# A change to a kernel

A Trainium2 kernel in Tile. Each change is traced through the code before it is run; then its result is given, and at the end why.

## The inputs

From the reference program:

~~~python
D_MODEL = 1024
BATCH = 1
SEQ = 256
DEPTH = 1
MEM_LEN = 256
D_CONV = D_MODEL
CONV_KERNEL = 31
D_SHORT = D_MODEL
SHORT_KERNEL = 3
D_POOL = D_MODEL
POOL_WINDOWS = (2, 4, 8, 16)
N_POOL_GROUPS = 4
POOL_GROUP = D_POOL // N_POOL_GROUPS
N_BRANCHES = 3
D_IN_PROJ = 2 * D_CONV + 3 * D_SHORT + D_POOL + N_BRANCHES * D_MODEL
N_XHEADS = 4
XHEAD_DIM = D_MODEL // N_XHEADS
N_EXPERTS = 32
TOP_K = 4
D_EXPERT = D_MODEL
SWIGLU_LIMIT = 7.0
SWIGLU_ALPHA = 1.702
EXPERT_BLOCK = 128
DEEPNORM_ALPHA = float((2 * DEPTH) ** 0.25)
DEEPNORM_BETA = float((8 * DEPTH) ** -0.25)
LN_EPS = 1e-5
kernel_name = "hybrid_conv_pool_xattn_moe_deepnorm"
~~~

The reference program's inputs, by name, type and shape:

~~~text
x: float32 [1, 256, 1024]
mem: float32 [1, 256, 1024]
mem_ln_g: float32 [1024]
mem_ln_b: float32 [1024]
w_in: float32 [1, 1024, 9216]
b_in: float32 [1, 9216]
conv_a_w: float32 [1, 31, 1024]
conv_a_b: float32 [1, 1024]
ln_a_g: float32 [1, 1024]
ln_a_b: float32 [1, 1024]
w_a_out: float32 [1, 1024, 1024]
b_a_out: float32 [1, 1024]
conv_b_w: float32 [1, 3, 1024]
w_b_out: float32 [1, 1024, 1024]
pool_w: float32 [1, 4, 256, 256]
pool_scale: float32 [1, 1024]
w_mix_out: float32 [1, 1024, 1024]
ln1_g: float32 [1, 1024]
ln1_b: float32 [1, 1024]
w_xq: float32 [1, 1024, 1024]
w_xk: float32 [1, 1024, 1024]
w_xv: float32 [1, 1024, 1024]
w_xo: float32 [1, 1024, 1024]
ln2_g: float32 [1, 1024]
ln2_b: float32 [1, 1024]
router_w: float32 [1, 1024, 32]
router_b: float32 [1, 32]
w_gu: float32 [1, 32, 1024, 2048]
b_gu: float32 [1, 32, 2048]
w_down: float32 [1, 32, 1024, 1024]
b_down: float32 [1, 32, 1024]
ln3_g: float32 [1, 1024]
ln3_b: float32 [1, 1024]
~~~

## The kernel

This version passes the check below. Parts that the changes do not touch are left out, as marked.

~~~python
from contextlib import ExitStack
from collections import deque
import numpy as np
import concourse.bass as bass
import concourse.tile as tile
from concourse import mybir
from concourse.bass import ds
from concourse._compat import with_exitstack
FP = mybir.dt.float32
FR = mybir.dt.float32r
BF = mybir.dt.bfloat16
I32 = mybir.dt.int32
AF = mybir.ActivationFunctionType
OP = mybir.AluOpType
AX = mybir.AxisListType.X
PSUM = bass.MemoryType.PSUM
D = 1024
T = 256
NE = 32
TAPS = 31
CAP = 64
ALPHA = float(2.0 ** 0.25)
EPS = 1e-5
LIMIT = 7.0
SWISH = 1.702
WINS = (2, 4, 8, 16)
PC = {}
_n = 0
for _name, _w in (("b_in", 72), ("conv_a", 8 * TAPS), ("conv_a_b", 8), ("ln_a_g", 8), ("ln_a_b", 8),
                  ("b_a_out", 8), ("conv_b", 24), ("pool_scale", 8), ("inv", 64), ("mem_g", 8), ("mem_b", 8),
                  ("ln2_g", 8), ("ln2_b", 8), ("router", 256), ("router_b", 32), ("b_gu", 512)):
    PC[_name] = _n
    _n += _w
NPAR = _n
NPAR1 = PC["router"]
NATIVE_IN = ()
POOL_AFTER = (3, 6)
def dense_order():
# ... lines 39 to 42 left out
    for i in range(8):
        o += [("in", 24 + i), ("in", 32 + i), ("in", 16 + i)]
        if i in POOL_AFTER:
            o.append(("pool", POOL_AFTER.index(i)))
    o += [("xv", (kp, 0)) for kp in range(4)]
    for i in range(8):
        o += [("b_out", i), ("in", 56 + i), ("in", 64 + i)]
    o += [("in", 48 + i) for i in range(8)]
    o += [("xk", i) for i in range(8)]
    o += [("a_out", i) for i in range(8)]
    o += [("mix", (kp, h)) for h in range(2) for kp in range(4)]
    o += [("xv", (kp, 1)) for kp in range(4)]
    o += [("xq", i) for i in range(8)]
    o += [("xo", (0, 0)), ("xo", (0, 1)), ("xo", (1, 0)), ("xo", (1, 1)),
          ("xo", (2, 0)), ("xo", (3, 0)), ("xo", (2, 1)), ("xo", (3, 1))]
    return o
ORDER = dense_order()
NU = len(ORDER)
NATIVE = {u for u, (k, a) in enumerate(ORDER) if k in ("xk", "xv") or (k == "in" and a in NATIVE_IN)}
RA, RE, RB = 5, 4, 12
UW = 2048
NR = RA + RE + RB
NW = NE * 12
RING_AT = tuple(range(28, 28 + 4 * 2 * RA, 4)) + tuple(range(106, 106 + 3 * 2 * RE, 3))
SLACK = 4
AHEAD = 4
ASLACK = 0
EARLY_BG = True
MEM_AT = 8
class Paced:
    def __init__(self, engine, clock, key):
        self._e, self._c, self._k = engine, clock, key
    def __getattr__(self, name):
        f = getattr(self._e, name)
        def call(*args, **kw):
            o = kw.get("out", args[0] if args else None)
            n = 1
            for x in o.shape[1:]:
                n *= x
            if self._k == "pe":
                rate = n / 2400.0
                if name == "transpose":
                    t = rate * 2
                else:
                    t = rate if args[1].dtype == FR else 4 * rate
            elif self._k == "act":
                t = 0.2 + n / 1400.0
            else:
                src = kw.get("in_", args[1] if len(args) > 1 else None)
                if name in ("bn_stats", "tensor_reduce"):
                    n = 1
                    for x in src.shape[1:]:
                        n *= x
                fast = name in ("tensor_scalar", "tensor_copy")
                t = 0.13 + n * (0.00052 if fast else 0.00104)
            self._c[self._k] += t
            return f(*args, **kw)
        return call
@with_exitstack
def trunk(ctx, tc, xT, xn, mem, wd, wm, bdn, par, rows, out, upto=None):
    nc = tc.nc
    clock = {"pe": 6.0, "dve": 4.0, "act": 4.0, "step": 0, "hold": 0}
    POOL, SP = nc.gpsimd, nc.sync
    PE, DVE, ACT = (Paced(e, clock, k) for e, k in ((nc.tensor, "pe"), (nc.vector, "dve"), (nc.scalar, "act")))
    ctx.enter_context(tc.manual_schedule())
    perm = ctx.enter_context(tc.tile_pool(name="perm", bufs=1))
    ringA = ctx.enter_context(tc.tile_pool(name="ringA", bufs=1))
    dense = ExitStack()
    early = ExitStack()
    ep = early.enter_context(tc.tile_pool(name="early", bufs=1, side="right"))
    bp = dense.enter_context(tc.tile_pool(name="big", bufs=1))
    big = {k: None for k in range(9)}
    dp = dense.enter_context(tc.tile_pool(name="dense", bufs=1))
    pp = dense.enter_context(tc.tile_pool(name="dpsum", bufs=1, space=PSUM))
    def slot(k, shape, dt, name):
        return bp.tile(shape, dt, name=name, tag=f"b{k}")
    raw, whi, wlo = {}, {}, {}
    LOOK = 2
    def load(u):
        raw[u] = dp.tile([128, D], FP, name="raw", tag="raw", bufs=3)
        SP.dma_start(out=raw[u], in_=wd[u])
    x_lo = slot(0, [128, 8, T], FR, "x_lo")
    aconv = slot(1, [128, 8, T], FP, "aconv")
    bu_hi = slot(2, [128, 8, T], FR, "bu_hi")
    K = slot(3, [128, 8, T], FP, "K")
    pool1 = slot(4, [128, 2, 4, T], FR, "pool1")
    x_hi = slot(5, [128, 8, T], FR, "x_hi")
    bu_lo = slot(6, [128, 8, T], FR, "bu_lo")
    pool0 = slot(7, [128, 2, 4, T], FR, "pool0")
    pooled = [pool0, pool1]
    memT = slot(8, [128, 8, T], FP, "memT")
    x_raw = ep.tile([128, 8, T], FP, name="x_raw", tag="x_raw")
    cprod = ep.tile([128, 8, T], FP, name="cprod")
# ... lines 136 to 141 left out
    pt = perm.tile([128, NPAR], FP, name="par")
    SP.dma_start(out=pt[:, :NPAR1], in_=par[:, :NPAR1])
    load(2)
    memn = ep.tile([128, 2, D], FP, name="memn", tag="e1")
    def mem_load():
        SP.dma_start(out=memn, in_=mem.rearrange("(c p) d -> p c d", p=128))
    def pc(name, j, n=1):
        return pt[:, PC[name] + j:PC[name] + j + n]
    jp = dp.tile([128, 128], I32, name="jp", tag="z5")
    POOL.iota(jp, pattern=[[1, 128]], base=0, channel_multiplier=-1)
    ident = perm.tile([128, 128], FP, name="ident")
    DVE.tensor_scalar(ident, jp, 0.0, None, op0=OP.is_equal)
    ones = perm.tile([128, 128], FP, name="ones")
    DVE.memset(ones, 1.0 / D)
    dummy = perm.tile([128, 1], FP, name="dummy")
    eps = perm.tile([128, 1], FP, name="eps")
    DVE.memset(eps, EPS)
    onesb = perm.tile([128, 128], BF, name="onesb")
    DVE.memset(onesb, 1.0)
    below = perm.tile([128, 128], BF, name="below")
    DVE.tensor_scalar(below, jp, 0.0, None, op0=OP.is_gt)
    slots = perm.tile([128, CAP], FP, name="slots")
    POOL.iota(slots, pattern=[[1, CAP]], base=1, channel_multiplier=0, allow_small_or_imprecise_dtypes=True)
    def split(hi, lo, src):
        ACT.activation(hi, src, AF.Copy)
        DVE.tensor_tensor(lo, src, hi, op=OP.subtract)
    pend = []
    def split_late(hi, lo, src):
        pend.append(lambda: split(hi, lo, src))
    def run_pend():
        while pend:
            pend.pop(0)()
    def split_raw(u):
        if u in NATIVE:
            return
        whi[u] = dp.tile([128, D], FR, name="whi", tag="whi", bufs=3)
        wlo[u] = dp.tile([128, D], FR, name="wlo", tag="wlo", bufs=3)
        split(whi[u], wlo[u], raw[u])
    def tmp(name, dt=FP, w=T):
        return dp.tile([128, w], dt, name=name, tag="t1", bufs=6)
    def pd(name="pd"):
        return pp.tile([128, 512], FP, name=name, tag="pd", bufs=5)
    def ptile(name="pt"):
        return pp.tile([128, 512], FP, name=name, tag="pt", bufs=3)
    def mm_ch(u, hi, lo, rw):
        p = pd()[:, :T]
        if u in NATIVE:
            w = raw[u].rearrange("p (k c) -> p k c", k=8)
            for k in range(8):
                PE.matmul(p, w[:, k, :], rw[:, k, :], start=(k == 0), stop=(k == 7))
        else:
            h = whi[u].rearrange("p (k c) -> p k c", k=8)
            l = wlo[u].rearrange("p (k c) -> p k c", k=8)
            for k in range(8):
                PE.matmul(p, h[:, k, :], hi[:, k, :], start=(k == 0), stop=False)
                PE.matmul(p, h[:, k, :], lo[:, k, :], start=False, stop=False)
                PE.matmul(p, l[:, k, :], hi[:, k, :], start=False, stop=(k == 7))
        return p
    def mm_tok(u, acc, hi, lo, rw, kp, first, last):
        for c in range(2):
            for k in range(2):
# ... lines 203 to 206 left out
                if u in NATIVE:
                    PE.matmul(acc[c], rw[:, kk, ts], raw[u][:, ws], start=s, stop=e)
                else:
                    PE.matmul(acc[c], hi[:, kk, ts], whi[u][:, ws], start=s, stop=False)
                    PE.matmul(acc[c], hi[:, kk, ts], wlo[u][:, ws], start=False, stop=False)
                    PE.matmul(acc[c], lo[:, kk, ts], whi[u][:, ws], start=False, stop=e)
    bg = deque()
    later = {}
    def run_bg(limit):
        while urgent and clock["dve"] < limit:
            urgent.popleft()()
        while clock["dve"] < limit and conv_step():
            pass
        while bg and clock["dve"] < limit and clock["step"] >= clock["hold"]:
            fn, hold = bg.popleft()
            fn()
            if hold:
                clock["hold"] = clock["step"] + hold
    def flush_bg():
        while conv_step():
            pass
        while bg:
            bg.popleft()[0]()
    def bgadd(fn, hold=0):
        bg.append((fn, hold))
    def at(key, fn):
        later.setdefault(key, []).append(fn)
    def ln_rows(pool, j, **kw):
        r = pool.tile([128, 2, D], FP, name=f"rows{j}", **kw)
        for a in range(2):
            POOL.dma_start(out=r[:, a, :], in_=rows[2 * j + a:2 * j + a + 1, :].to_broadcast([128, D]))
        return r
    def ln_tiles(n):
        st = perm.tile([128, 2, 2, 6], FP, name=f"st{n}", tag="ln_st")
        mv = perm.tile([128, 2, 2], FP, name=f"mv{n}", tag="ln_mv")
        rs = perm.tile([128, 3, 2], FP, name=f"rs{n}", tag="ln_rs")
        return st, mv, rs
    def ln_part(t, c, h, st):
        DVE.bn_stats(out=st[:, c, h, :], in_=t[:, c, h * 512:(h + 1) * 512])
    def ln_scale(c, st, mv, rs, shift):
        c0, c1 = (c, c + 1) if c is not None else (0, 2)
        for k in range(c0, c1):
            DVE.bn_aggr(out=mv[:, k, :], in_=st[:, k])
        ACT.activation(rs[:, 0, c0:c1], mv[:, c0:c1, 1], AF.Sqrt, bias=eps)
        DVE.reciprocal(rs[:, 1, c0:c1], rs[:, 0, c0:c1])
        if shift:
            DVE.scalar_tensor_tensor(rs[:, 2, c0:c1], mv[:, c0:c1, 0], -1.0, rs[:, 1, c0:c1],
                                     op0=OP.mult, op1=OP.mult)
    def ln_apply(o, t, c, mv, rs, g, b):
        DVE.scalar_tensor_tensor(t[:, c, :], t[:, c, :], mv[:, c, 0:1], g, op0=OP.subtract, op1=OP.mult)
        DVE.scalar_tensor_tensor(o[:, c, :], t[:, c, :], rs[:, 1, c:c + 1], b, op0=OP.mult, op1=OP.add)
    def ln_unit(o, t, c, mv, rs, act):
        if act:
            ACT.activation(o[:, c, :], t[:, c, :], AF.Identity, scale=rs[:, 1, c:c + 1], bias=rs[:, 2, c:c + 1])
        else:
            DVE.tensor_scalar(o[:, c, :], t[:, c, :], mv[:, c, 0:1], rs[:, 1, c:c + 1],
                              op0=OP.subtract, op1=OP.mult)
    def transposed(src, evac):
        for j in range(4):
            p = ptile("tr").rearrange("p (d t) -> p d t", d=2)
            for c in range(2):
                for d in range(2):
                    k = 2 * j + d
                    PE.transpose(p[:, d, c * 128:(c + 1) * 128], src[:, c, k * 128:(k + 1) * 128], ident)
            evac(j, p)
    def mem_norm():
        st, mv, rs = ln_tiles(0)
        for c in range(2):
            for h in range(2):
                ln_part(memn, c, h, st)
        ln_scale(None, st, mv, rs, True)
        for c in range(2):
            ln_unit(memn, memn, c, mv, rs, True)
    def mem_transpose():
        def ev(j, p):
            for d in range(2):
                k = 2 * j + d
                ACT.activation(memT[:, k, :], p[:, d, :], AF.Identity, scale=pc("mem_g", k), bias=pc("mem_b", k))
        transposed(memn, ev)
    upad = [ep.tile([128, TAPS - 1 + T], FP, name=f"u{i}") for i in range(8)]
    for i in range(8):
        POOL.memset(upad[i][:, :TAPS - 1], 0.0)
    prods = {"n": 0}
    def conv_first(i):
        for j in (i, i + 1):
            ACT.activation(aconv[:, j, :], upad[j][:, 0:T], AF.Identity, bias=pc("conv_a_b", j),
                           scale=pc("conv_a", j * TAPS))
    def conv_prod(i, k):
        n = prods["n"]
        prods["n"] += 1
        if n == 0:
            prods["buf"] = [cprod, ep.tile([128, 8, T], FP, name="cprod", tag="x_raw")]
        n %= 8
        t = prods["buf"][n // 4][:, 2 * (n % 4):2 * (n % 4) + 2, :]
        for j in range(2):
            ACT.activation(t[:, j, :], upad[i + j][:, k:k + T], AF.Identity, scale=pc("conv_a", (i + j) * TAPS + k))
        prods[i, k] = t
    def conv_tap(i, k):
        if (i, k) in prods:
            a = aconv[:, i:i + 2, :]
            DVE.tensor_tensor(a, a, prods.pop((i, k)), op=OP.add)
            return
        for j in (i, i + 1):
            a = aconv[:, j, :]
            DVE.scalar_tensor_tensor(a, upad[j][:, k:k + T], pc("conv_a", j * TAPS + k), a, op0=OP.mult, op1=OP.add)
    ready, active, plan = deque(), deque(), deque()
    def conv_pair(i):
        ready.append((i, deque(range(TAPS))))
    def conv_plan():
        while len(active) < 2 and ready:
            active.append(ready.popleft())
        if active:
# ... lines 319 to 327 left out
    def conv_step():
        while len(plan) <= AHEAD and (active or ready):
            conv_plan()
        if not plan:
            return False
        i, k = plan.popleft()
        if k:
            conv_tap(i, k)
        if k == TAPS - 1:
            conv_sum(i)
        return True
    an_hi = an_lo = None
    csum = {}
    def conv_sum(i):
        if i == 0:
            csum["s"] = perm.tile([128, T], FP, name="csum", tag="lgT")
            DVE.tensor_tensor(csum["s"], aconv[:, 0], aconv[:, 1], op=OP.add)
        else:
            for j in range(2):
                DVE.tensor_tensor(csum["s"], csum["s"], aconv[:, i + j], op=OP.add)
    def ln_a():
# ... lines 349 to 353 left out
        def red(src):
            box["p"] = ptile("mean")[:, :T]
            PE.matmul(box["p"], ones, src(), start=True, stop=True)
        def center():
            for h in range(2):
                s = slice(4 * h, 4 * h + 4)
                DVE.tensor_tensor(aconv[:, s], aconv[:, s], box["p"][:, None, :].to_broadcast([128, 4, T]),
                                  op=OP.subtract)
                ACT.activation(sq[:, s], aconv[:, s], AF.Square)
        def tree():
            DVE.tensor_tensor(sq[:, 0:2], sq[:, 0:2], sq[:, 2:4], op=OP.add)
            DVE.tensor_tensor(sq[:, 4:6], sq[:, 4:6], sq[:, 6:8], op=OP.add)
            DVE.tensor_tensor(sq[:, 0:2], sq[:, 0:2], sq[:, 4:6], op=OP.add)
            DVE.tensor_tensor(sq[:, 0], sq[:, 0], sq[:, 1], op=OP.add)
        def fin():
            std = tmp("std")
            ACT.activation(std, box["p"], AF.Sqrt, bias=eps)
            DVE.reciprocal(std, std)
            box["r"] = std
        def quarter(h):
            s = slice(2 * h, 2 * h + 2)
            DVE.tensor_tensor(aconv[:, s], aconv[:, s], box["r"][:, None, :].to_broadcast([128, 2, T]), op=OP.mult)
            for i in range(2 * h, 2 * h + 2):
                ACT.activation(sq[:, i, :], aconv[:, i, :], AF.Sigmoid, bias=pc("ln_a_b", i), scale=pc("ln_a_g", i))
                DVE.tensor_scalar(aconv[:, i, :], aconv[:, i, :], pc("ln_a_g", i), pc("ln_a_b", i),
                                  op0=OP.mult, op1=OP.add)
        def finish(h):
            s = slice(2 * h, 2 * h + 2)
            DVE.tensor_tensor(aconv[:, s], aconv[:, s], sq[:, s], op=OP.mult)
            split(an_hi[:, s], an_lo[:, s], aconv[:, s])
        bgadd(lambda: red(lambda: csum["s"]))
        bgadd(center)
        bgadd(tree, 1)
        bgadd(lambda: red(lambda: sq[:, 0]))
        bgadd(fin)
        bgadd(lambda: quarter(0))
        for h in range(1, 4):
            bgadd(lambda h=h: quarter(h))
            bgadd(lambda h=h: finish(h - 1))
        bgadd(lambda: finish(3))
    PADW = 16
    wpad = [dp.tile([128, 2, PADW + T], FP, name=f"wp{i}", tag=f"z{i}") for i in (0, 1, 2, 5)]
# ... lines 396 to 399 left out
    def flush_urgent():
        while urgent:
            urgent.popleft()()
    def pool_in(c, p):
        g, j = divmod(c, 2)
        cur = wpad[3 * (g % 2)]
        ACT.activation(cur[:, j, PADW:], p, AF.Identity, bias=pc("b_in", 40 + c))
        if j == 0:
            return
# ... lines 409 to 411 left out
        def grow(k, n):
            src, dst = box["src"], wpad[1 + n % 2]
            DVE.tensor_tensor(dst[:, :, PADW:], src[:, :, PADW:], src[:, :, PADW - k:PADW - k + T], op=OP.add)
            box["src"] = dst
        def fin():
            src = box["src"]
            pf = box["pf"] = dp.tile([128, 2, T], FP, name="pf", tag="z4")
            DVE.scalar_tensor_tensor(pf, src[:, :, PADW:], 1.0 / win, cur[:, :, PADW:], op0=OP.mult, op1=OP.subtract)
            inv = pc("inv", g * 16, win)
            DVE.tensor_tensor(pf[:, :, :win], src[:, :, PADW:PADW + win],
                              inv[:, None, :].to_broadcast([128, 2, win]), op=OP.mult)
            DVE.tensor_tensor(pf[:, :, :win], pf[:, :, :win], cur[:, :, PADW:PADW + win], op=OP.subtract)
        def out():
            l = (g % 2) * 2
            split(pooled[g // 2][:, 0, l:l + 2], pooled[g // 2][:, 1, l:l + 2], box["pf"])
        k, n = 1, 0
        while k < win:
            urgent.append(lambda k=k, n=n: grow(k, n))
            k, n = 2 * k, n + 1
        urgent.append(fin)
        urgent.append(out)
    def mm_pool(u, h):
# ... lines 434 to 436 left out
        for j in range(4):
            p = pd()[:, :T]
            for k in range(2):
                s = (j // 2) * 2 + k
                PE.matmul(p, wh[:, j, k], pooled[h][:, 0, s], start=(k == 0), stop=False)
                PE.matmul(p, wh[:, j, k], pooled[h][:, 1, s], start=False, stop=False)
                PE.matmul(p, wl[:, j, k], pooled[h][:, 0, s], start=False, stop=(k == 1))
            c = 4 * h + j
            ACT.activation(m[:, c, :], p, AF.Identity, scale=pc("pool_scale", c))
    cpt = dp.tile([128, 2, 2 + T], FP, name="cp", tag="z3")
    POOL.memset(cpt[:, :, :2], 0.0)
    hold = {}
    def ev_gate_c(i, p):
        t = tmp("gc")
        ACT.activation(t, p, AF.Identity, bias=pc("b_in", 24 + i))
        hold["gc"] = t
    def ev_v(i, p):
        cv = cpt[:, i % 2, :]
        DVE.scalar_tensor_tensor(cv[:, 2:], p, pc("b_in", 32 + i), hold["gc"], op0=OP.add, op1=OP.mult)
        t = tmp("c3")
        w = lambda k: pc("conv_b", i * 3 + k)
        ACT.activation(t, cv[:, 0:T], AF.Identity, scale=w(0))
        DVE.scalar_tensor_tensor(t, cv[:, 1:1 + T], w(1), t, op0=OP.mult, op1=OP.add)
        DVE.scalar_tensor_tensor(t, cv[:, 2:2 + T], w(2), t, op0=OP.mult, op1=OP.add)
        hold["c3"] = t
    def ev_gate_b(i, p):
        t = tmp("bu")
        DVE.scalar_tensor_tensor(t, p, pc("b_in", 16 + i), hold["c3"], op0=OP.add, op1=OP.mult)
        split_late(bu_hi[:, i, :], bu_lo[:, i, :], t)
    state = {}
    def ev_q(i, p):
        h, j = divmod(i, 2)
        if j == 0:
            state["q", h] = dp.tile([128, 2, T], FP, name="q", tag=f"z{h % 2}")
        ACT.activation(state["q", h][:, j, :], p, AF.Copy, scale=1.0 / 16.0)
    def scores(h):
        q = state["q", h]
        sp = ptile("sc").rearrange("p (c m) -> p c m", c=2)
        for c in range(2):
            for kd in range(2):
                PE.matmul(sp[:, c, :], q[:, kd, c * 128:(c + 1) * 128], K[:, 2 * h + kd, :],
                          start=(kd == 0), stop=(kd == 1))
        mx = dp.tile([128, 4], FP, name="mx", tag="mx", bufs=2)
        DVE.tensor_reduce(out=mx[:, 0:2], in_=sp, axis=AX, op=OP.max, negate=True)
        pr = dp.tile([128, 2, T], FP, name="pr", tag=f"z{2 + h % 2}")
        for c in range(2):
            ACT.activation(pr[:, c, :], sp[:, c, :], AF.Exp, bias=mx[:, c:c + 1], accum_out=mx[:, 2 + c:3 + c])
        DVE.reciprocal(mx[:, 2:4], mx[:, 2:4])
        for c in range(2):
            DVE.tensor_scalar(pr[:, c, :], pr[:, c, :], mx[:, 2 + c:3 + c], None, op0=OP.mult)
        state["pr", h] = pr
    def prob_t(h):
        p = ptile("prT").rearrange("p (m t) -> p m t", m=2)
        for mc in range(2):
            for c in range(2):
                PE.transpose(p[:, mc, c * 128:(c + 1) * 128], state["pr", h][:, c, mc * 128:(mc + 1) * 128], ident)
        t = dp.tile([128, 2, T], FP, name="prTs", tag=f"z{4 + h % 2}")
        ACT.activation(t, p, AF.Copy)
        state["prT", h] = t
    def pv(h):
        t = state["prT", h]
        p = ptile("pv").rearrange("p (d t) -> p d t", d=2)
        for d in range(2):
            c0 = h * 256 + d * 128
            for mc in range(2):
                PE.matmul(p[:, d, :], state["V"][:, mc, c0:c0 + 128], t[:, mc, :], start=(mc == 0), stop=(mc == 1))
        split(state["o_hi"][:, 2 * h:2 * h + 2, :], state["o_lo"][:, 2 * h:2 * h + 2, :], p)
# ... lines 504 to 506 left out
    def router_fold():
        wb = tmp("wb").rearrange("p (k e) -> p k e", k=8)
        sh3 = [128, 8, NE]
        sw = tmp("sw")[:, :2 * NE].rearrange("p (a e) -> p a e", a=2)
        DVE.tensor_tensor(wb, rw, pc("ln2_b", 0, 8)[:, :, None].to_broadcast(sh3), op=OP.mult)
        DVE.tensor_tensor(rw, rw, pc("ln2_g", 0, 8)[:, :, None].to_broadcast(sh3), op=OP.mult)
        for a, src in enumerate((rw, wb)):
            DVE.tensor_reduce(out=sw[:, a, :], in_=src.rearrange("p k e -> p e k"), axis=AX, op=OP.add)
        state["sw"] = sw
    def router_sums():
        p = ptile("sw")[:, :2 * NE].rearrange("p (a e) -> p a e", a=2)
        PE.matmul(p, ones, state["sw"], start=True, stop=True)
        DVE.tensor_scalar(swg[:, 0, :], p[:, 0, :], float(D), None, op0=OP.mult)
        DVE.scalar_tensor_tensor(swg[:, 1, :], p[:, 1, :], float(D), pc("router_b", 0, NE), op0=OP.mult, op1=OP.add)
    def router_half(h):
        x1 = state["x1"]
        if h == 0:
            state["lp"] = ptile("lgT")
        rT = {}
        for j in (2 * h, 2 * h + 1):
            p = pd("tr").rearrange("p (d t) -> p d t", d=2)
            for d in range(2):
                for c in range(2):
                    k = 2 * j + d
                    PE.transpose(p[:, d, c * 128:(c + 1) * 128], x1[:, c, k * 128:(k + 1) * 128], ident)
            rT[j] = dp.tile([128, 2, T], FP, name="rT", tag=f"z{j}")
            ACT.activation(rT[j][:, 0], p[:, 0], AF.Copy)
            if h == 1:
                ln_part(x1, j - 2, 1, state["ln"][0])
            DVE.tensor_copy(out=rT[j][:, 1], in_=p[:, 1])
        for k in range(4 * h, 4 * h + 4):
            PE.matmul(state["lp"][:NE, :T], rw[:, k, :], rT[k // 2][:, k % 2], start=(k == 0), stop=(k == 7))
    def residual(base, acc, h, c):
        s = slice(h * 512, (h + 1) * 512)
        DVE.scalar_tensor_tensor(base[:, c, s], base[:, c, s], ALPHA, acc[c], op0=OP.mult, op1=OP.add)
    ring = {}
    pools = {"ra": ringA}
    def ring_place(n):
        k = n % NR
        p, k = ("ra", k) if k < RA else ("re", k - RA) if k < RA + RE else ("rb", k - RA - RE)
        return pools[p], f"{p}{k}"
    def ring_load(n, pool, tag, parts=1):
        ring[n] = pool.tile([128, UW], FP, name="ring", tag=tag)
        w = UW // parts
        return [lambda i=i: SP.dma_start(out=ring[n][:, i * w:(i + 1) * w], in_=wm[n, :, i * w:(i + 1) * w])
                for i in range(parts)]
    def sigm(p, arg, o):
        ACT.activation(o, p, AF.Sigmoid, bias=pc("b_in", arg))
        return o
    def evac(u, kind, arg, p):
        if kind == "in":
            if arg < 8:
                state["pa"] = p
            elif arg < 16:
                i = arg - 8
                sg = sigm(p, arg, tmp("sg"))
                DVE.scalar_tensor_tensor(upad[i][:, TAPS - 1:], state["pa"], pc("b_in", i), sg,
                                         op0=OP.add, op1=OP.mult)
                if i % 2 == 1:
                    conv_pair(i - 1)
                    if i == 7:
                        ln_a()
            elif arg < 24:
                ev_gate_b(arg - 16, p)
            elif arg < 32:
                ev_gate_c(arg - 24, p)
            elif arg < 40:
                ev_v(arg - 32, p)
            elif arg < 48:
                pool_in(arg - 40, p)
            elif arg < 56:
                sigm(p, arg, state["sa"][:, arg - 48, :])
            elif arg < 64:
                sg = sigm(p, arg, tmp("sb"))
                DVE.tensor_tensor(sg, state["yb"], sg, op=OP.mult)
                state["t"] = sg
            else:
                i = arg - 64
                sg = sigm(p, arg, tmp("sc"))
                DVE.tensor_tensor(m[:, i, :], m[:, i, :], sg, op=OP.mult)
                DVE.tensor_tensor(m[:, i, :], m[:, i, :], state["t"], op=OP.add)
        elif kind == "xk":
            ACT.activation(K[:, arg, :], p, AF.Copy)
        elif kind == "b_out":
            state["yb"] = p
        elif kind == "a_out":
            t = tmp("ya")
            DVE.scalar_tensor_tensor(t, p, pc("b_a_out", arg), state["sa"][:, arg, :], op0=OP.add, op1=OP.mult)
            DVE.tensor_tensor(m[:, arg, :], m[:, arg, :], t, op=OP.add)
            split_late(state["m_hi"][:, arg, :], state["m_lo"][:, arg, :], m[:, arg, :])
        elif kind == "xq":
            ev_q(arg, p)
    operand = {"in": lambda: (x_hi, x_lo, x_raw), "xk": lambda: (None, None, memT),
               "b_out": lambda: (bu_hi, bu_lo, None), "a_out": lambda: (an_hi, an_lo, None),
               "xq": lambda: (state["x1_hi"], state["x1_lo"], None)}
    def step(u):
        kind, arg = ORDER[u]
        clock["step"] = u
        if u + LOOK + 1 < NU:
            load(u + LOOK + 1)
        if u + LOOK < NU:
            split_raw(u + LOOK)
        run_pend()
# ... lines 610 to 616 left out
        elif kind == "pool":
            mm_pool(u, arg)
        else:
            kp, h = arg
            if kp == 0:
                state["acc", h] = [pd("acc") for _ in range(2)]
            acc = state["acc", h]
            if kind == "xv":
                if arg == (0, 0):
                    state["V"] = slot(4, [128, 2, D], FP, "V")
                mm_tok(u, acc, None, None, memT, kp, kp == 0, kp == 3)
                if kp == 3:
                    for c in range(2):
                        ACT.activation(state["V"][:, c, h * 512:(h + 1) * 512], acc[c], AF.Copy)
            else:
                hi, lo = (state["m_hi"], state["m_lo"]) if kind == "mix" else (state["o_hi"], state["o_lo"])
                mm_tok(u, acc, hi, lo, None, kp, kp == 0, kp == 3)
                if kp == 3:
                    if h == 0:
                        state["ln"] = ln_tiles(1 if kind == "mix" else 2)
                    for c in range(2):
                        residual(state["x1"], acc, h, c)
                    if kind == "mix" or h == 0:
                        for c in range(2):
                            ln_part(state["x1"], c, h, state["ln"][0])
        clock["dve"] = max(clock["dve"], clock["pe"] - 3.0)
        clock["act"] = max(clock["act"], clock["pe"] - 3.0)
        for f in later.pop(("post", u), []):
            f()
        run_bg(clock["pe"] + SLACK)
    first = {ka: u for u, ka in enumerate(ORDER)}
    at(("post", MEM_AT), mem_load)
    at(("post", MEM_AT + 4), mem_norm)
    at(("post", MEM_AT + 7), mem_transpose)
    for h in range(4):
        u = first["xq", 2 * h + 1]
        at(("post", u + 1), lambda h=h: scores(h))
        at(("post", u + 3), lambda h=h: prob_t(h))
        at(("post", u + 4), lambda h=h: pv(h))
    def ln1_tail():
        x1, (st, mv, rs), r = state["x1"], state["ln"], state["rows1"]
        ln_scale(None, st, mv, rs, False)
        for c in range(2):
            ln_apply(x1, x1, c, mv, rs, r[:, 0, :], r[:, 1, :])
    def ln1_transpose():
        hi = slot(1, [128, 8, T], FR, "x1_hi")
        lo = slot(2, [128, 8, T], FR, "x1_lo")
        state["x1_hi"], state["x1_lo"] = hi, lo
        transposed(state["x1"], lambda j, p: split(hi[:, 2 * j:2 * j + 2, :], lo[:, 2 * j:2 * j + 2, :], p))
    at(("post", first["mix", (3, 1)]), ln1_tail)
    at(("post", first["mix", (1, 0)]), router_fold)
    at(("post", first["mix", (3, 0)]), router_sums)
    at(("post", first["xo", (2, 1)]), lambda: router_half(0))
    def rows2_scale():
        ACT.activation(state["rows2"], state["rows2"], AF.Copy, scale=ALPHA)
    at(("post", first["xq", 6]), rows2_scale)
    def preload(func):
        ACT.activation(dummy, eps, func)
    at(("post", first["xo", (3, 0)]), lambda: preload(AF.Sqrt))
    at(("post", first["xq", 0] - 1), ln1_transpose)
    for i, s in enumerate(pieces):
        split(x_hi[:, s], x_lo[:, s], x_raw[:, s])
        if i == 0:
            split_raw(0)
    split_raw(1)
    for u in range(NU):
        kind, arg = ORDER[u]
        if u in RING_AT:
            n, i = divmod(RING_AT.index(u), 2)
            if i == 0:
                halves = ring_load(n, *ring_place(n), 2)
            halves[i]()
        if u == 12:
            SP.dma_start(out=pt[:, NPAR1:], in_=par[:, NPAR1:])
        if (kind, arg) == ("pool", 0):
            m = ep.tile([128, 8, T], FP, name="m", tag="e1")
        if (kind, arg) == ("in", 48):
            state["sa"] = slot(7, [128, 8, T], FP, "sa")
        if (kind, arg) == ("a_out", 0):
            flush_bg()
            state["m_hi"] = slot(2, [128, 8, T], FR, "m_hi")
            state["m_lo"] = slot(6, [128, 8, T], FR, "m_lo")
        if (kind, arg) == ("mix", (0, 0)):
            early.close()
            pools["re"] = ctx.enter_context(tc.tile_pool(name="ringE", bufs=1, side="right", reuse_waits="tile"))
            state["x1"] = slot(7, [128, 2, D], FP, "x1")
            POOL.dma_start(out=state["x1"], in_=xn.rearrange("(c p) d -> p c d", p=128))
            state["rows1"] = ln_rows(bp, 0, tag="b0")
        if (kind, arg) == ("xq", 0):
            state["rows2"] = ln_rows(bp, 1, tag="b8")
            state["o_hi"] = slot(5, [128, 8, T], FR, "o_hi")
            state["o_lo"] = slot(6, [128, 8, T], FR, "o_lo")
        step(u)
    x1, (st, mv, rs) = state["x1"], state["ln"]
    router_half(1)
    for c in range(2):
        DVE.bn_aggr(out=mv[:, c, :], in_=st[:, c])
    lgT = perm.tile([NE, T], FP, name="lgT", tag="lgT")
    ACT.activation(rs[:, 0, :], mv[:, :, 1], AF.Sqrt, bias=eps)
    ACT.activation(lgT, state["lp"][:NE, :T], AF.Copy)
    r2 = state["rows2"]
    dense.close()
    pools["rb"] = ctx.enter_context(tc.tile_pool(name="ringB", bufs=1, reuse_waits="tile"))
    mw = ctx.enter_context(tc.tile_pool(name="moew", bufs=1, reuse_waits="tile"))
    mq = ctx.enter_context(tc.tile_pool(name="mpsum", bufs=1, space=PSUM, reuse_waits="tile"))
    def fetch(n, now=True):
        if n < NW and n not in ring:
            todo = ring_load(n, *ring_place(n), 2 if n == NW - 1 else 1)
            if not now:
                return todo
            for f in todo:
                f()
        return []
    first_loads = [fetch(n, False) for n in range(RA + RE, NR)]
    for n in [*range(8), *range(9, RB), 8]:
        for f in first_loads[n]:
            f()
    yn = mw.tile([128, 2, D], FP, name="yn", tag="yn")
    DVE.reciprocal(rs[:, 1, :], rs[:, 0, :])
    DVE.scalar_tensor_tensor(rs[:, 2, :], mv[:, :, 0], -1.0, rs[:, 1, :], op0=OP.mult, op1=OP.mult)
    lbase = spare[:, 1]
    for c in range(2):
        DVE.scalar_tensor_tensor(lbase[:, c, :], swg[:, 0, :], rs[:, 2, c:c + 1], swg[:, 1, :], op0=OP.mult, op1=OP.add)
    for c in range(2):
        ln_unit(yn, x1, c, mv, rs, True)
    def misc(name="mi"):
        return mq.tile([128, 512], FP, name=name, tag="mi")
    acc = [[mq.tile([128, 512], FP, name=f"acc{c}{h}") for h in range(2)] for c in range(2)]
    lq = misc("lg")
    for c in range(2):
        PE.transpose(lq[:, c * NE:(c + 1) * NE], lgT[:, c * 128:(c + 1) * 128], ident[:NE, :NE])
    sh = [128, 2, NE]
    def rt(name, dt=FP, shape=None):
        return mw.tile(shape or sh, dt, name=name)
    PADE = 16
    rtmp = mw.tile([128, 512], FP, name="rtmp", tag="act")
    w = 2 * (PADE + NE)
    eqp = [rtmp[:, i * w:(i + 1) * w].rearrange("p (c e) -> p c e", c=2) for i in range(3)]
# ... lines 755 to 758 left out
    for c in range(2):
        DVE.scalar_tensor_tensor(lg[:, c, :], lq[:, c * NE:(c + 1) * NE], rs[:, 1, c:c + 1], lbase[:, c, :],
                                 op0=OP.mult, op1=OP.add)
    m8 = rt("m8", shape=[128, 2, 8])
    for c in range(2):
        DVE.max(out=m8[:, c, :], in_=lg[:, c, :])
    v4 = m8[:, :, 3:4].to_broadcast(sh)
    eq = eqp[0][:, :, PADE:]
    DVE.tensor_tensor(eq, lg, v4, op=OP.is_equal)
    DVE.tensor_tensor(gt, lg, v4, op=OP.is_gt)
    ngm = rt("ngm", shape=[128, 2])
    left = rt("left", shape=[128, 2])
    between = [lambda: DVE.tensor_scalar(ngm, m8[:, :, 0], -1.0, None, op0=OP.mult),
               lambda: DVE.tensor_reduce(out=left, in_=gt, axis=AX, op=OP.add),
               lambda: None,
               lambda: DVE.tensor_scalar(left, left, -1.0, 4.0, op0=OP.mult, op1=OP.add), lambda: None]
    src, k, n = eqp[0], 1, 0
    while k < NE:
# ... lines 777 to 781 left out
    for c in range(2):
        ACT.activation(ex[:, c, :], lg[:, c, :], AF.Exp, bias=ngm[:, c:c + 1])
    preload(AF.Sigmoid)
    DVE.tensor_tensor(sel, src[:, :, PADE:], left[:, :, None].to_broadcast(sh), op=OP.is_le)
    DVE.tensor_tensor(sel, sel, eq, op=OP.mult)
    selb = rt("selb", BF)
    DVE.tensor_tensor(selb, sel, gt, op=OP.add)
    pq = misc("pos")
    PE.matmul(pq[:, 0:NE], below, selb[:, 0, :], start=True, stop=True)
    PE.matmul(pq[:, NE:2 * NE], onesb, selb[:, 0, :], start=True, stop=False)
    PE.matmul(pq[:, NE:2 * NE], below, selb[:, 1, :], start=False, stop=True)
    PE.matmul(pq[:, 2 * NE:3 * NE], onesb, selb[:, 0, :], start=True, stop=False)
    PE.matmul(pq[:, 2 * NE:3 * NE], onesb, selb[:, 1, :], start=False, stop=True)
    posm = rt("posm")
    DVE.scalar_tensor_tensor(posm, pq[:, :2 * NE].rearrange("p (c e) -> p c e", c=2), 1.0, selb,
# ... lines 797 to 800 left out
    def finish_routing():
        DVE.tensor_copy(out=cmx, in_=pq[0:1, 2 * NE:3 * NE])
        DVE.tensor_tensor(ex, ex, selb, op=OP.mult)
        DVE.tensor_reduce(out=left, in_=ex, axis=AX, op=OP.add)
        DVE.reciprocal(left, left)
        DVE.tensor_tensor(gates, ex, left[:, :, None].to_broadcast(sh), op=OP.mult)
        DVE.tensor_copy(out=cnt[:, :NE], in_=cmx)
        DVE.tensor_reduce(out=cmx[:, 0:1], in_=cmx, axis=AX, op=OP.max)
        DVE.tensor_copy(out=cnt[:, NE:], in_=cmx[:, 0:1])
    def hpt():
        return mq.tile([128, 512], FP, name="hp", tag="hp", bufs=2)
    def ypt():
        return mq.tile([128, 512], FP, name="yp", tag="yp")
    def onehot(g):
        s4 = [128, 2, 2, CAP]
        G = mw.tile(s4, FP, name="G", tag="G")
        DVE.tensor_tensor(G, posm[:, :, 2 * g:2 * g + 2][:, :, :, None].to_broadcast(s4),
                          slots[:, None, None, :].to_broadcast(s4), op=OP.is_equal)
        xg = mw.tile([128, 8, 2 * CAP], FP, name="xg", tag="xg", bufs=2)
        return xg, G
    def gather(xg, G, p, k0, n):
        p = p.rearrange("p (d t) -> p d t", d=4)
        for k in range(k0, k0 + n):
            for c in range(2):
                PE.matmul(p[:, k % 4, :], yn[:, c, k * 128:(k + 1) * 128], G[:, c].rearrange("p a b -> p (a b)"),
                          start=(c == 0), stop=(c == 1))
        for k in range(k0, k0 + n):
            if k % 2 == 0:
                ACT.activation(xg[:, k, :], p[:, k % 4, :], AF.Identity, scale=pc("ln2_g", k), bias=pc("ln2_b", k))
            else:
                DVE.tensor_scalar(xg[:, k, :], p[:, k % 4, :], pc("ln2_g", k), pc("ln2_b", k),
                                  op0=OP.mult, op1=OP.add)
    def spread(g, G):
        s4 = [128, 2, 2, CAP]
        Gg = mw.tile(s4, FP, name="Gg", tag="sg")
        DVE.tensor_tensor(Gg, G, gates[:, :, 2 * g:2 * g + 2][:, :, :, None].to_broadcast(s4), op=OP.mult)
        p = misc("gtp")[:, :T].rearrange("p (c t) -> p c t", c=2)
        for c in range(2):
            PE.transpose(p[:, c, :], Gg[:, c].rearrange("p a b -> p (a b)"), ident)
        GT = mw.tile([128, 2, 128], FP, name="GT", tag="GT")
        ACT.activation(GT, p, AF.Copy)
        return GT
    def up_part(hp, xs, w, ks):
        wv = w.rearrange("p (k h c) -> p k h c", h=2, c=512)
        for i, kk in enumerate(ks):
            for h in range(2):
                PE.matmul(hp[64 * h:64 * h + 64, :], xs(kk), wv[:, i, h, :], start=(kk == 0), stop=(kk == 7))
    def act_half(hs, bias, act, b):
        hT = misc("hT").rearrange("p (q h t) -> p q h t", q=4, h=2)
        for q in range(4):
            PE.transpose(hT[:, q].rearrange("p a b -> p (a b)"), hs[:, q * 128:(q + 1) * 128], ident)
        hb = mw.tile([128, 4, 2, CAP], FP, name="hb", tag="hb")
        DVE.tensor_tensor(hb, hT, bias.rearrange("p (q h) -> p q h", h=2)[:, :, :, None]
                          .to_broadcast([128, 4, 2, CAP]), op=OP.add)
        sg = mw.tile([128, 4, CAP], FP, name="sg", tag="sg")
        DVE.tensor_scalar(hb[:, :, 0, :], hb[:, :, 0, :], LIMIT, None, op0=OP.min)
        ACT.activation(sg, hb[:, :, 0, :], AF.Sigmoid, scale=SWISH)
        DVE.tensor_scalar(hb[:, :, 1, :], hb[:, :, 1, :], LIMIT, -LIMIT, op0=OP.min, op1=OP.max)
        DVE.scalar_tensor_tensor(hb[:, :, 1, :], hb[:, :, 1, :], 1.0, hb[:, :, 0, :], op0=OP.add, op1=OP.mult)
        DVE.tensor_tensor(act[:, 4 * b:4 * b + 4, :], hb[:, :, 1, :], sg, op=OP.mult)
    def down(yp, act, w, fs):
        wv = w.rearrange("p (k h c) -> p k h c", h=2, c=512)
        for i, f in enumerate(fs):
            for h in range(2):
                PE.matmul(yp[64 * h:64 * h + 64, :], act[:, f, :], wv[:, i, h, :], start=(f == 0), stop=(f == 7))
    def evac_h(hp):
        hs = mw.tile([128, 512], FP, name="hs", tag="hs")
        ACT.activation(hs, hp, AF.Copy)
        return hs
    def evac_y(ys, yp, po):
        ACT.activation(ys[po:po + 64, 0:512], yp[0:64, :], AF.Copy)
        DVE.tensor_copy(out=ys[po:po + 64, 512:1024], in_=yp[64:128, :])
    def new_ys(name="ys"):
        return mw.tile([128, D], FP, name=name, tag="ys")
    def scatter(GTp, ys, rows_):
        for c in range(2):
            for h in range(2):
                PE.matmul(acc[c][h], GTp[:rows_, c, :], ys[:rows_, h * 512:(h + 1) * 512], start=False, stop=False)
    groups = {0: onehot(0)}
    finish_routing()
    bd = mw.tile([NE, D], FP, name="bd", tag="ys")
    POOL.dma_start(out=bd, in_=bdn)
    yf = mw.tile([128, D], FP, name="yf", tag="xg", bufs=2)
    yf = [[yf[:, :512], yf[:, 512:]], [mw.tile([128, 512], FP, name="yf", tag=t) for t in ("hb", "hs")]]
# ... lines 885 to 889 left out
    def acc_residual(c):
        for h in range(2):
            PE.matmul(acc[c][h], ident, yf[c][h], start=True, stop=False)
    def acc_bias():
        gp = misc("gT")
        for c in range(2):
            PE.transpose(gp[:NE, c * 128:(c + 1) * 128], gates[:, c, :], ident)
        gT = perm.tile([NE, T], FP, name="gT", tag="lgT")
        ACT.activation(gT, gp[:NE, :T], AF.Copy)
        for c in range(2):
            for h in range(2):
                PE.matmul(acc[c][h], gT[:, c * 128:(c + 1) * 128], bd[:, h * 512:(h + 1) * 512],
                          start=False, stop=False)
    def overflow():
        kw = dict(min_val=0, max_val=T, skip_runtime_bounds_check_because="a count of tokens")
        top = nc.values_load(cnt[0:1, NE:NE + 1], **kw)
        wv = wm.rearrange("(e u) p c -> e u p c", u=12)
        bg = pt[:, PC["b_gu"]:PC["b_gu"] + 512].rearrange("p (e n) -> p e n", e=NE)
        with tc.If(top > CAP):
            with tc.For_i(0, NE, 1) as e:
                ce = nc.values_load(cnt[0:1, ds(e, 1)], **kw)
                for j in range(1, T // CAP):
                    with tc.If(ce > CAP * j):
                        over_block(e, j, wv, bg)
    def over_block(e, j, wv, bg):
        col = mw.tile([128, 20], FP, name="col", tag="col")
        DVE.tensor_scalar(col[:, 0:2], posm[:, :, ds(e, 1)].rearrange("p c e -> p (c e)"), float(-CAP * j), None,
                          op0=OP.add)
        DVE.tensor_copy(out=col[:, 2:4], in_=gates[:, :, ds(e, 1)].rearrange("p c e -> p (c e)"))
        DVE.tensor_copy(out=col[:, 4:20], in_=bg[:, ds(e, 1), :].rearrange("p e n -> p (e n)"))
        G = mw.tile([128, 2, CAP], FP, name="Go", tag="Go")
# ... lines 921 to 923 left out
        xo = mw.tile([128, 512], FP, name="xgo", tag="hb")
# ... lines 925 to 931 left out
        act = mw.tile([128, 8, CAP], FP, name="act", tag="act")
        def piece(u, k):
            w = new_ys("wo")
            SP.dma_start(out=w, in_=wv[ds(e, 1), u, :, k * 1024:(k + 1) * 1024].rearrange("e p c -> (e p) c"))
            return w
# ... lines 937 to 945 left out
        Gg = mw.tile(s3, FP, name="Ggo", tag="sg")
# ... lines 947 to 950 left out
        GT = mw.tile([CAP, 2, 128], FP, name="GTo", tag="hs")
# ... lines 952 to 957 left out
    for e in range(NE):
# ... lines 959 to 967 left out
        act = mw.tile([128, 8, CAP], FP, name="act", tag="act")
        hp0, hp1 = hpt(), hpt()
        def up(hp, b, q):
            n = n0 + 4 * b + q
            up_part(hp, xs, ring[n], (2 * q, 2 * q + 1))
            fetch(n + NR)
        def dn(q):
            n = n0 + 8 + q
            down(yp, act, ring[n], (2 * q, 2 * q + 1))
            fetch(n + NR)
# ... lines 978 to 1007 left out
        if i == 0:
            GT = spread(g, G)
# ... lines 1010 to 1013 left out
        if e == NE - 1:
            GTlo = mw.tile([64, 2, 128], FP, name="GTlo", tag="Go")
            DVE.tensor_copy(out=GTlo, in_=GT[64:128])
            r3 = mw.tile([128, 2, D], FP, name="rows3", tag="yn")
# ... lines 1018 to 1024 left out
        if e == NE - 1:
            yl_ys = mw.tile([128, 512], FP, name="yl_ys", tag="hs")
# ... lines 1027 to 1034 left out
    st, mv, rs = ln_tiles(3)
    o3 = [mw.tile([128, D], FP, name="o3", tag="xg", bufs=2) for _ in range(2)]
# ... lines 1037 to 1056 left out
def col_units(w):
    n = w.shape[1] // 128
    return np.asarray(w).reshape(8, 128, n, 128).transpose(2, 1, 0, 3).reshape(n, 128, 1024)
def row_units(w):
    return {(kp, h): np.ascontiguousarray(
        w[kp * 256:(kp + 1) * 256, h * 512:(h + 1) * 512].reshape(2, 128, 512).transpose(1, 0, 2)).reshape(128, 1024)
        for kp in range(4) for h in range(2)}
def pack(i):
    f = {k: np.asarray(v) for k, v in i.items()}
    x, mem = f["x"][0], f["mem"][0]
# ... lines 1067 to 1081 left out
    def col(v, n):
        return np.asarray(v).reshape(n, 128).T
    def chw(w, taps):
        return w.reshape(taps, 8, 128).transpose(2, 1, 0).reshape(128, 8 * taps)
# ... lines 1086 to 1100 left out
def kernel(**inputs):
# ... lines 1102 to 1105 left out
    for name, a in pack(inputs):
        a = np.ascontiguousarray(a)
        arrays[f"in_{name}"] = a
        args.append(nc.dram_tensor(f"in_{name}", a.shape, mybir.dt.from_np(a.dtype), kind="ExternalInput").ap())
    args.append(nc.dram_tensor("out_0", (T, D), FP, kind="ExternalOutput").ap())
# ... lines 1111 to 1115 left out
~~~

## The check

Each version is built for the chip and then run in the instruction-level simulator with its race detector on. The run must end, and the outputs must be finite and agree with the reference within bounds. A version can fail by a data race, a semaphore race, a deadlock, NaN or inf, wrong values, a read of memory that it has not written, or a refusal by the build. The simulator fills memory that was never written with NaN and refuses most reads of bytes that still belong to an earlier tile. Tile gives a tile its slot at its first write; tiles of one tag take their slots in the order in which the code first writes them, while other ready work may be reordered; a deadlock over slots is found when the kernel is built.

## Change 1, to the kernel above

~~~diff
--- before.py
+++ after.py
@@ -62,6 +62,10 @@
 RA, RE, RB = 5, 4, 12
 UW = 2048
 NR = RA + RE + RB
+BIG = tuple(f"b{i}" for i in range(9))
+RB_TAGS = BIG[:7] + ("rb0", "rb1", "rb2") + BIG[7:]
+RB_AT = (NU - 13, NU - 12) + tuple(range(NU - 7, NU))
+RB_AT = RB_AT[:len(RB_AT) // 2 * 2]
 NW = NE * 12
 RING_AT = tuple(range(28, 28 + 4 * 2 * RA, 4)) + tuple(range(106, 106 + 3 * 2 * RE, 3))
 SLACK = 4
@@ -110,7 +114,7 @@
     dense = ExitStack()
     early = ExitStack()
     ep = early.enter_context(tc.tile_pool(name="early", bufs=1, side="right"))
-    bp = dense.enter_context(tc.tile_pool(name="big", bufs=1))
+    bp = ctx.enter_context(tc.tile_pool(name="big", bufs=1))
     big = {k: None for k in range(9)}
     dp = dense.enter_context(tc.tile_pool(name="dense", bufs=1))
     pp = dense.enter_context(tc.tile_pool(name="dpsum", bufs=1, space=PSUM))
@@ -269,20 +273,38 @@
                     k = 2 * j + d
                     PE.transpose(p[:, d, c * 128:(c + 1) * 128], src[:, c, k * 128:(k + 1) * 128], ident)
             evac(j, p)
-    def mem_norm():
-        st, mv, rs = ln_tiles(0)
-        for c in range(2):
+    def mem_norm(u):
+        st, mv, rs = mem_ln = [perm.tile([128] + list(x.shape[1:]), FP, name=f"mem{i}")
+                               for i, x in enumerate(ln_tiles(0))]
+        def stats(c):
             for h in range(2):
                 ln_part(memn, c, h, st)
-        ln_scale(None, st, mv, rs, True)
+            DVE.bn_aggr(out=mv[:, c, :], in_=st[:, c])
+        def root():
+            ACT.activation(rs[:, 0, :], mv[:, :, 1], AF.Sqrt, bias=eps)
+        def scale():
+            DVE.reciprocal(rs[:, 1, :], rs[:, 0, :])
+            DVE.scalar_tensor_tensor(rs[:, 2, :], mv[:, :, 0], -1.0, rs[:, 1, :], op0=OP.mult, op1=OP.mult)
+        def turn(j):
+            p = ptile("tr").rearrange("p (d t) -> p d t", d=2)
+            for c in range(2):
+                for d in range(2):
+                    k = 2 * j + d
+                    PE.transpose(p[:, d, c * 128:(c + 1) * 128], memn[:, c, k * 128:(k + 1) * 128], ident)
+            def ev():
+                for d in range(2):
+                    k = 2 * j + d
+                    ACT.activation(memT[:, k, :], p[:, d, :], AF.Identity, scale=pc("mem_g", k), bias=pc("mem_b", k))
+            at(("post", u + 12 + j), ev)
+        at(("post", u), mem_load)
+        at(("post", u + 4), lambda: stats(0))
+        at(("post", u + 5), lambda: stats(1))
+        at(("post", u + 7), root)
+        at(("post", u + 8), scale)
         for c in range(2):
-            ln_unit(memn, memn, c, mv, rs, True)
-    def mem_transpose():
-        def ev(j, p):
-            for d in range(2):
-                k = 2 * j + d
-                ACT.activation(memT[:, k, :], p[:, d, :], AF.Identity, scale=pc("mem_g", k), bias=pc("mem_b", k))
-        transposed(memn, ev)
+            at(("post", u + 9 + c), lambda c=c: ln_unit(memn, memn, c, mv, rs, True))
+        for j in range(4):
+            at(("post", u + 11 + j), lambda j=j: turn(j))
     upad = [ep.tile([128, TAPS - 1 + T], FP, name=f"u{i}") for i in range(8)]
     for i in range(8):
         POOL.memset(upad[i][:, :TAPS - 1], 0.0)
@@ -540,11 +562,15 @@
         s = slice(h * 512, (h + 1) * 512)
         DVE.scalar_tensor_tensor(base[:, c, s], base[:, c, s], ALPHA, acc[c], op0=OP.mult, op1=OP.add)
     ring = {}
-    pools = {"ra": ringA}
+    pools = {}
     def ring_place(n):
         k = n % NR
-        p, k = ("ra", k) if k < RA else ("re", k - RA) if k < RA + RE else ("rb", k - RA - RE)
-        return pools[p], f"{p}{k}"
+        if k < RA:
+            return ringA, f"ra{k}"
+        if k < RA + RE:
+            return pools["re"], f"re{k - RA}"
+        tag = RB_TAGS[k - RA - RE]
+        return (bp if tag in BIG else pools["rb"]), tag
     def ring_load(n, pool, tag, parts=1):
         ring[n] = pool.tile([128, UW], FP, name="ring", tag=tag)
         w = UW // parts
@@ -645,9 +671,7 @@
             f()
         run_bg(clock["pe"] + SLACK)
     first = {ka: u for u, ka in enumerate(ORDER)}
-    at(("post", MEM_AT), mem_load)
-    at(("post", MEM_AT + 4), mem_norm)
-    at(("post", MEM_AT + 7), mem_transpose)
+    mem_norm(MEM_AT)
     for h in range(4):
         u = first["xq", 2 * h + 1]
         at(("post", u + 1), lambda h=h: scores(h))
@@ -685,6 +709,11 @@
             n, i = divmod(RING_AT.index(u), 2)
             if i == 0:
                 halves = ring_load(n, *ring_place(n), 2)
+            halves[i]()
+        if u in RB_AT:
+            n, i = divmod(RB_AT.index(u), 2)
+            if i == 0:
+                halves = ring_load(RA + RE + n, *ring_place(RA + RE + n), 2)
             halves[i]()
         if u == 12:
             SP.dma_start(out=pt[:, NPAR1:], in_=par[:, NPAR1:])
@@ -727,10 +756,8 @@
             for f in todo:
                 f()
         return []
-    first_loads = [fetch(n, False) for n in range(RA + RE, NR)]
-    for n in [*range(8), *range(9, RB), 8]:
-        for f in first_loads[n]:
-            f()
+    for n in range(RA + RE, NR):
+        fetch(n)
     yn = mw.tile([128, 2, D], FP, name="yn", tag="yn")
     DVE.reciprocal(rs[:, 1, :], rs[:, 0, :])
     DVE.scalar_tensor_tensor(rs[:, 2, :], mv[:, :, 0], -1.0, rs[:, 1, :], op0=OP.mult, op1=OP.mult)
~~~

### Trace

1. The diff, hunk by hunk.
 - Constants: `BIG`, `RB_TAGS` (12 tags), and `RB_AT`, cut to an even length.
 - `bp` is entered on `ctx` instead of `dense`, so tags b0 to b8 outlive `dense.close()`.
 - `mem_norm(u)`: memory normalisation is spread over hooks u to u+15. It has three new `perm` tiles and takes one `pt` PSUM tile per `turn`.
 - `ring_place`: slots 9 to 20 map to b0..b6, rb0..rb2, b7, b8.
 - The calls at `MEM_AT` become `mem_norm(MEM_AT)`.
 - Unit loop: a second block `if u in RB_AT`, working through the variable `halves`.
 - After `dense.close()`: `fetch(n)` in order for 9..20.

2. Number of units. `dense_order` is partly left out, but the printed `evac` handles "in" arguments 0 to 71, matching `b_in` of width 72 and D_IN_PROJ = 9216 = 72 x 128. The rest are pool 2, xv 8, b_out 8, xk 8, a_out 8, mix 8, xq 8, xo 8. The total is 72 + 58 = 130. The tail is printed: xo at 122..129, xq at 114..121, xv second half at 110..113, mix at 102..109. `RING_AT` then has 106..127 for the right-side ring, which opens at mix (0,0) = 102. That agrees with NU = 130.

3. Pool nesting and space. The left side holds perm, ringA, big, then dense. Closing `dense` pops only the pools above big, so the nesting stays last-in first-out. Big's 9 slots of 8 x 256 x 4 = 8192 bytes plus three rb slots of 2048 x 4 = 8192 bytes make 12, the same as the former 12 ringB slots. The new perm tiles take 24 x 4, 4 x 4 and 6 x 4 = 136 bytes before padding, so growth is small.

4. Is `memT` ready in time, and can `turn` hold its PSUM tile too long? With u = 8: load at 8, stats at 12 and 13, root 15, scale 16, units 17 and 18, turns 19..22, evacuations 20..23. Each `ev` registers at a later key than the one being popped, so it is run. At most two of these `pt` tiles are live against three buffers. `m`, which reuses tag e1, is made at ("pool", 0), after 12 printed units and the omitted 24, near 36. The first xv follows later still. The tiles of `ln_tiles(0)` now only lend their shapes, and every column of the new `rs` that `ln_unit` reads (rows 1 and 2) is written by `scale`. This place holds.

5. Are b0 to b3 free when the early ring tiles want them? `RB_AT` before the cut is 117, 118, 123..129, nine entries. Cut to eight: 117, 118, 123, 124, 125, 126, 127, 128.
 - b0: rows1, last read by `ln1_tail` after 109. Free.
 - b1 and b2: x1_hi and x1_lo, last read by xq at 121, taken at 123 and 125.
 - b3: K, last read by `scores(3)` after 122, taken at 127.
 No SP wait here depends on a weight load queued behind it: the weights of unit 121 are loaded in step 118, before the b1 load at 123.

6. Late readers of b7 and b8. `fetch(19)` and `fetch(20)` come in the code before `ln_unit(yn, x1, ...)` and before the later use of `r2`. They are last among these SP loads, and the x1 readers are on ACT. The former rb7 load had the same need for x1's bytes to be released. Whether the r2 readers reach a cycle rests on left-out lines 885 to 889; nothing printed closes one.

7. Both blocks in the unit loop use one name: `halves = ring_load(...)` when i == 0, then `halves[i]()`. Can the pairs interleave? `RING_AT` for the right ring pairs (106,109) n=5, (112,115) n=6, (118,121) n=7, (124,127) n=8. `RB_AT` pairs (117,118) tile 9, (123,124) tile 10, (125,126) tile 11, (127,128) tile 12. They do interleave.

8. The trips by hand, with the `RING_AT` block first in each trip.
 - u=115: index 13, so i=1; second half of tile 6, correct.
 - u=117: `halves` = tile 9's list; half 0 of tile 9.
 - u=118: the first block sets `halves` = tile 7's list and runs half 0. The second block has index 1, so i=1, and does not reassign; `halves[1]()` writes half 1 of tile 7. Tile 9 gets nothing.
 - u=121: `halves[1]()` writes half 1 of tile 7 again.
 - u=123: half 0 of tile 10.
 - u=124: first block makes tile 8, half 0; second block, i=1, writes half 1 of tile 8. Tile 10 gets nothing.
 - u=125, 126: both halves of tile 11.
 - u=127: first block, i=1, repeats half 1 of tile 11; second block makes tile 12 and writes half 0.
 - u=128: half 1 of tile 12.
 Columns 1024..2047 of tiles 9 and 10 are therefore never loaded by this loop.

9. Does anything load them later? `fetch` tests `n not in ring`. `ring_load` has put 9 and 10 in `ring`, so `fetch(9)` and `fetch(10)` return []. The fetches from the expert loop ask for n + 21 and build new tiles. Nothing fills the gap.

10. Are the missing bytes read? Expert 0 with n0 = 0: `dn(q)` uses `ring[8 + q]`, so q=1 reads tile 9 and q=2 reads tile 10. In `down`, `wv[:, i, h, :]` with i=1 covers columns 1024..2047, f = 3 and f = 5. The matmul reads columns of tile 9 that no DMA wrote under that tile. The slot b0 there last held rows1; b1 held x1_hi. The simulator refuses most reads of bytes that still belong to an earlier tile, this matmul's among them.

11. The repeated DMAs to tiles 7 and 11 write identical data through tracked tiles, and Tile inserts the ordering between them, so they are only extra work.

12. Weighing. The unfilled halves arise on every schedule, from Python name binding alone. The b7 and b8 waits are merely possible trouble. The forecast is a refused read at expert 0's down projection, in the second half of ring tile 9, before a value can come out wrong.

Verdict before the run: it reads memory that it has not written, or goes out of bounds (chance of passing: 3 in 100).

### Result

The version read memory that it had not written, or went out of bounds.

~~~text
RuntimeError: Attempt to read data for sbuf tensor ring_4177 (id: 463) accessed memory that's potentially conflicting with
  - rows0_3815 (line 239, id: 409)
~~~

## Trying a fix

Step 8 found it: the shared `halves` leaves tile 9's second half unloaded. `ring_4177` (id 463) is that tile in b0; `rows0_3815` (id 409, line 239) is b0's earlier `ln_rows(bp, 0, tag="b0")`. The `RB_AT` block needs its own list, which mends tile 10 too.

~~~diff
--- before.py
+++ after.py
@@ -714,6 +714,6 @@
             n, i = divmod(RB_AT.index(u), 2)
             if i == 0:
-                halves = ring_load(RA + RE + n, *ring_place(RA + RE + n), 2)
-            halves[i]()
+                rb_halves = ring_load(RA + RE + n, *ring_place(RA + RE + n), 2)
+            rb_halves[i]()
         if u == 12:
             SP.dma_start(out=pt[:, NPAR1:], in_=par[:, NPAR1:])
~~~

Each pair now keeps its own list: 117 and 118 fill tile 9, 123 and 124 tile 10, while 118, 121, 124 and 127 serve tiles 7 and 8. Pool sizes and first writes stay as they were, so the build should pass again. The risk is a fault hidden behind the refused read, chiefly around the late loads into b7 and b8 while `x1` and `r2` are still to be read; nothing printed closes a cycle there. Chance of passing: 85 in 100.

The patched version passed the check.

The run confirms that separate lists cure the fault; the patched version was not run on a chip. The patch adds no ordering, and it gives up neither an overlap nor a part of the change. Tiles 9 and 10 were mended together, so neither was tested alone. Renaming the list in the `RING_AT` block, or keeping lists by tile number, would serve as well.

## Why change 1 failed

The deciding rule is name binding in the code: a name shared by two blocks holds whichever list was bound last. The refusal is the simulator's. Before the change one block used `halves`, and both halves of a tile were issued before the next binding. By the code, a chip would multiply old layer-norm rows (tile 9) and old `x1_hi` values (tile 10) as expert weights and give wrong values (not run).

The trace in hindsight. Steps 7 to 10 decided it.

Step 6's "the x1 readers are on ACT" holds only for the printed late reader it discusses, `ln_unit`; `router_half(1)`, which comes before the fetches in the code, also reads x1 through `PE.transpose` and through `ln_part` on DVE. Its remark about the former rb7 load is a guess about addresses.

Step 4's count of 24 omitted units and step 10's n0 = 0 rest on left-out lines.

The doubt in step 6 about b7 and b8 is settled for the build and the simulator by the patched version, which keeps those lines.

To carry over. When a copied load block shares a loop with the original and keeps state between trips, list both trip schedules and check that no rebinding of a shared name by the other block falls between one block's binding and its last use of it.
